# Two-layer block: S5 state-space scan, latent attention, product-key expert layers

A Trainium2 kernel in Tile, and a series of changes to it. Each change is traced through the code, then its result is given.

`s5_params` builds the discretised S5 parameters mostly on the Vector and GpSimd engines, while `ada` streams modulation weights through tag `row` into TensorE and writes `modT` and `mods`. `s5_input` scales and shifts the input tiles `u` in place. `s5_prep` then turns Kronecker products into the scan input `X` and the local kernels `kext`, `s5_scan` runs 95 recurrence steps on the Vector engine, and `s5_readout` multiplies `u`, `X` and `Mout` on TensorE. `merge` interleaves these generators by estimated time while the program is traced. Tracked dependencies between tile accesses order the engines, and the slot counts of the tags `k2`, `k4`, `k16`, `row` and `c5` bound how far work runs ahead.

## The inputs

The reference program's inputs, by name, type and shape:

~~~text
x: float32 [1, 512, 1024]
c: float32 [1, 1024]
ctx: float32 [1, 256, 1024]
c_ctx: float32 [1024]
ada_w: float32 [2, 1024, 6144]
ada_b: float32 [2, 6144]
ln_g: float32 [2, 2, 1024]
ln_b: float32 [2, 2, 1024]
s5_a_re: float32 [1, 2, 64, 64]
s5_a_im: float32 [1, 2, 64, 64]
s5_log_dt: float32 [1, 2, 64]
s5_b_re: float32 [1, 2, 64, 64, 16]
s5_b_im: float32 [1, 2, 64, 64, 16]
s5_c_re: float32 [1, 2, 64, 16, 64]
s5_c_im: float32 [1, 2, 64, 16, 64]
s5_d: float32 [1, 1024]
s5_w_glu: float32 [1, 1024, 1024]
s5_w_o: float32 [1, 1024, 1024]
mla_w_dq: float32 [1, 1024, 384]
mla_q_norm: float32 [1, 384]
mla_w_uq: float32 [1, 384, 1536]
mla_w_dkv: float32 [1, 1024, 320]
mla_kv_norm: float32 [1, 256]
mla_w_ukv: float32 [1, 256, 2048]
mla_w_o: float32 [1, 1024, 1024]
peer_w_q: float32 [2, 1024, 1024]
peer_keys: float32 [2, 8, 2, 128, 64]
peer_u: float32 [2, 16384, 1024]
peer_v: float32 [2, 16384, 1024]
~~~

## The kernel

This version passes the check below. Parts that the changes do not touch are left out, as marked.

~~~python
import math
from contextlib import ExitStack
import concourse.bass as bass
import concourse.tile as tile
from concourse import mybir
from concourse._compat import with_exitstack
from concourse.masks import make_identity
F32 = mybir.dt.float32
F32R = mybir.dt.float32r
BF16 = mybir.dt.bfloat16
I32 = mybir.dt.int32
U32 = mybir.dt.uint32
AF = mybir.ActivationFunctionType
ALU = mybir.AluOpType
AX = mybir.AxisListType
PSUM = bass.MemoryType.PSUM
DRAM = bass.MemoryType.DRAM
D = 1024
KD = 8
T_CTX = 256
T_LAT = 512
T = 768
NCH = 96
CH_CTX = 32
G = 64
ALPHA = 4.0 ** 0.25
LN_EPS = 1e-5
RMS_EPS = 1e-6
TWO_PI = 2.0 * math.pi
MAGIC = 12582912.0
NEXP = 16384
N4 = 20
N2 = 8
NC = 14
NROW = 5
NACT = 2
FA = 0.8
R0, R1 = 2.4, 3.0
A0, A1 = 40, 40
GA = 2
KB = 2
TP, TM, TS, TA = 4.7, 9.0, 1.05, 2.9
LA, LD = 3, 5
def dap(t, off, ap):
    return bass.AP(tensor=t.tensor, offset=t.offset + off, ap=ap)
def merge(*streams, side=()):
    clocks = [[0.0, n, s, n < len(streams)] for n, s in enumerate(streams + tuple(side))]
    while any(c[3] for c in clocks):
        c = min(clocks, key=lambda c: (c[0], c[1]))
        try:
            c[0] += next(c[2])
        except StopIteration:
            clocks.remove(c)
def drain(stream):
    for _ in stream:
        pass
def chain(*streams):
    for s in streams:
        yield from s
def pipeline(steps, ahead):
    got = []
    for n in range(len(steps) + ahead):
        if n < len(steps):
            got.append(steps[n][0]())
        if n >= ahead:
            yield steps[n - ahead][1](got[n - ahead])
            got[n - ahead] = None
def scaled(stream, f):
    for x in stream:
        yield x * f
class Net:
    def __init__(self, ctx, tc, a, out, dbg=None):
# ... lines 73 to 75 left out
        self.sb = ctx.enter_context(tc.tile_pool(name="sb", bufs=1))
        self.pp = ctx.enter_context(tc.tile_pool(name="ps", bufs=8, space=PSUM))
        self.dram = ctx.enter_context(tc.tile_pool(name="dram", bufs=1, space=DRAM))
        self.phases = ctx.enter_context(ExitStack())
        self.ident = self.sb.tile([128, 128], F32, name="ident")
        make_identity(nc, self.ident)
        self.iota128 = self.sb.tile([128, 128], F32, name="iota128")
        nc.gpsimd.iota(self.iota128, pattern=[[1, 128]], base=0, channel_multiplier=0, allow_small_or_imprecise_dtypes=True)
        self.iota16 = self.sb.tile([128, 16, 16], BF16, name="iota16")
        nc.gpsimd.iota(self.iota16, pattern=[[1, 16], [0, 16]], base=0, channel_multiplier=0,
                       allow_small_or_imprecise_dtypes=True)
        self.mods = self.dram.tile([2, 2, 6 * D], F32, name="mods")
        self.modT = [self.sb.tile([128, 2, 6, KD], F32, name=f"modT{l}") for l in range(2)]
        self.hd = [self.dram.tile([128, D], F32, name=f"hd{i}") for i in range(6)]
    def phase(self, name):
        self.phases.close()
        self.pool = self.phases.enter_context(self.tc.tile_pool(name=name, bufs=1, reuse_waits="tile"))
    def big(self, shape, name, dt=F32):
        return self.pool.tile(shape, dt, name=name)
    def spare(self, shape, name, dt=F32):
        return self.pool.tile(shape, dt, tag="spare", bufs=max(3, len(self.tiles)), name=name)
    def t16(self, shape, name, dt=F32):
        return self.sb.tile(shape, dt, tag="k16", bufs=2, name=name)
    def t4(self, shape, name, dt=F32):
        return self.sb.tile(shape, dt, tag="k4", bufs=N4, name=name)
    def row(self, shape, name, dt=F32):
        return self.sb.tile(shape, dt, tag="row", bufs=NROW, name=name)
    def t2(self, shape, name, dt=F32):
        return self.sb.tile(shape, dt, tag="k2", bufs=N2, name=name)
    def c5(self, shape, name, dt=F32):
        return self.sb.tile(shape, dt, tag="c5", bufs=NC, name=name)
    def sm(self, shape, name, dt=F32, bufs=2):
        return self.sb.tile(shape, dt, tag=name, bufs=bufs, name=name)
    def ps(self, shape, name):
        return self.pp.tile(shape, F32, tag="b", name=name)
    def dump(self, name, ap):
        if name in self.dbg:
            self.nc.sync.dma_start(out=self.dbg[name], in_=ap)
    def load(self, out, in_):
        self.nc.sync.dma_start(out=out, in_=in_)
    def row_bc(self, src, off, name, n=D, tile=None):
        t = (tile or self.t4)([128, n], name)
        self.load(t, dap(src, off, [[0, 128], [1, n]]))
        return t
    def mod_row(self, l, s, i):
        return self.row_bc(self.mods, (l * 2 + s) * 6 * D + i * D, "mrow")
    def ada_setup(self):
        nc = self.nc
        cc = self.sm([128, KD, 2], "cc", bufs=1)
        self.load(cc, self.a["cc"])
        self.par = self.t2([128, 3, 64], "par")
        self.load(self.par, self.a["s5_par"])
        self.sc = self.t2([128, KD, 32], "sc")
        nc.gpsimd.memset(self.sc, 0.0)
        nc.scalar.activation(out=self.sc[:, :, 0:2], in_=cc, func=AF.Silu)
    def ada(self, l, q):
        nc = self.nc
        ps = self.ps([128, 512], "ada_ps")
        for k in range(KD):
            for hf in range(2):
                w = self.row([128, D], "ada_wt")
                c0 = (2 * q + hf) * D
                self.load(w, self.a["ada_w"][l, k * 128:(k + 1) * 128, c0:c0 + D])
                for x in range(2):
                    g = 2 * hf + x
                    nc.tensor.matmul(out=ps[32 * g:32 * g + 32, :], lhsT=self.sc[:, k, :],
                                     rhs=w[:, x * 512:(x + 1) * 512], start=(k == 0), stop=(k == KD - 1))
                yield 1.5
            if k == KD - 2:
                bias = self.t2([128, 512], "abias")
                nc.gpsimd.memset(bias, 0.0)
                src = self.a["ada_b"]
                for g in range(4):
                    self.load(bias[32 * g:32 * g + 2, :],
                              bass.AP(tensor=src.tensor, offset=src.offset + l * 6 * D + q * 2 * D + g * 512,
                                      ap=[[0, 2], [1, 512]]))
        r = self.t2([128, 512], "ada_r")
        nc.vector.tensor_tensor(out=r, in0=ps, in1=bias, op=ALU.add)
        for g in range(4):
            self.load(dap(self.mods, l * 12 * D + q * 2 * D + g * 512, [[6 * D, 2], [1, 512]]), r[32 * g:32 * g + 2, :])
        tp = self.ps([128, 4, 128], "ada_tp")
        for b in range(4):
            nc.tensor.transpose(out=tp[:, b, :], in_=r[:, b * 128:(b + 1) * 128], identity=self.ident)
        nc.vector.tensor_copy(
            out=self.modT[l][:, :, 2 * q:2 * q + 2, :].rearrange("p s i (x b) -> p s (i x) b", x=2),
            in_=tp.rearrange("p b (g s) -> p s g b", g=4)[:, 0:2])
        lo = {0: 1, 1: None, 2: 0}[q]
        if lo is not None:
            o = self.modT[l][:, :, 2 * q + lo, :]
            nc.vector.tensor_scalar(out=o, in0=o, scalar1=1.0, scalar2=None, op0=ALU.add)
        yield 1.0
# ... lines 167 to 200 left out
    def transpose_to(self, dst, src, nblk):
        nc = self.nc
        for b0 in range(0, nblk, 4):
            n = min(4, nblk - b0)
            ps = self.ps([128, 4, 128], "tp_ps")
            for b in range(n):
                nc.tensor.transpose(out=ps[:, b, :], in_=src[:, (b0 + b) * 128:(b0 + b + 1) * 128], identity=self.ident)
            nc.scalar.copy(out=dst[:, b0:b0 + n, :], in_=ps[:, 0:n, :])
    def mod_transpose(self, h, l, s, i):
        nc = self.nc
        mT = self.t4([128, KD, 128], "mT")
        for k4 in range(2):
            tp = self.ps([128, 4, 128], "mt_ps")
            for k in range(4):
                nc.tensor.transpose(out=tp[:, k, :], in_=h[:, (k4 * 4 + k) * 128:(k4 * 4 + k + 1) * 128], identity=self.ident)
            for k in range(4):
                kk = k4 * 4 + k
# ... lines 218 to 220 left out
    def split(self, hi, lo, x, lo_eng):
        self.nc.scalar.copy(out=hi, in_=x)
        lo_eng.tensor_tensor(out=lo, in0=x, in1=hi.bitcast(F32), op=ALU.subtract)
    def exp_acc(self, out, x):
        V = self.nc.vector
        C = [128, 64]
        xc, k, r, half = (self.c5(C, f"ex_{n}") for n in ("x", "k", "r", "h"))
        V.tensor_scalar(out=xc, in0=x, scalar1=-87.3, scalar2=88.7, op0=ALU.max, op1=ALU.min)
        V.tensor_scalar(out=k, in0=xc, scalar1=1.4426950408889634, scalar2=MAGIC, op0=ALU.mult, op1=ALU.add)
        V.tensor_scalar(out=k, in0=k, scalar1=MAGIC, scalar2=None, op0=ALU.subtract)
        V.scalar_tensor_tensor(out=r, in0=k, scalar=-0.693359375, in1=xc, op0=ALU.mult, op1=ALU.add)
        V.scalar_tensor_tensor(out=r, in0=k, scalar=2.12194440e-4, in1=r, op0=ALU.mult, op1=ALU.add)
# ... lines 233 to 237 left out
        V.tensor_scalar(out=half, in0=k, scalar1=0.5, scalar2=MAGIC, op0=ALU.mult, op1=ALU.add)
        V.tensor_scalar(out=half, in0=half, scalar1=MAGIC, scalar2=None, op0=ALU.subtract)
        V.tensor_tensor(out=k, in0=k, in1=half, op=ALU.subtract)
        for e in (half, k):
            V.tensor_scalar(out=e, in0=e, scalar1=127.0, scalar2=8388608.0, op0=ALU.add, op1=ALU.mult)
            ei = self.c5(C, "ex_i", I32)
            V.tensor_copy(out=ei, in_=e)
            V.tensor_tensor(out=out, in0=out, in1=ei.bitcast(F32), op=ALU.mult)
    def sin_acc(self, out, x, shift):
        V = self.nc.vector
        C = [128, 64]
        k, r = self.c5(C, "sn_k"), self.c5(C, "sn_r")
        V.tensor_scalar(out=k, in0=x, scalar1=1.0 / TWO_PI, scalar2=shift / TWO_PI, op0=ALU.mult, op1=ALU.add)
        V.tensor_scalar(out=k, in0=k, scalar1=MAGIC, scalar2=None, op0=ALU.add)
        V.tensor_scalar(out=k, in0=k, scalar1=MAGIC, scalar2=None, op0=ALU.subtract)
        V.scalar_tensor_tensor(out=r, in0=k, scalar=-6.28125, in1=x, op0=ALU.mult, op1=ALU.add)
        V.scalar_tensor_tensor(out=r, in0=k, scalar=-1.9350051879882812e-3, in1=r, op0=ALU.mult, op1=ALU.add)
# ... lines 255 to 259 left out
    def s5_params(self):
        nc, a, par = self.nc, self.a, self.par
        V, GP = nc.vector, nc.gpsimd
        sel = self.t2([128, 2, 2, 64], "sel2")
        GP.tensor_copy(out=sel, in_=self.ident.rearrange("p (x q) -> p x q", x=2).unsqueeze(2).to_broadcast([128, 2, 2, 64]))
        self.sel = self.t4([128, 8, 8, 16], "sel")
        GP.tensor_copy(out=self.sel, in_=self.ident.rearrange("p (r c) -> p r c", r=8).unsqueeze(2)
                       .to_broadcast([128, 8, 8, 16]))
        ada = self.ada(0, 0)
        for _ in range(NROW):
            next(ada)
        Bt = [self.t4([128, 64, 16], f"Bt{r}") for r in range(2)]
        for r in range(2):
            self.load(Bt[r], a["s5_b"][:, r])
        for _ in range(2 * KD - NROW):
            next(ada)
        self.u = [self.t16([128, 32, NCH], f"u{x}") for x in range(2)]
        for x in range(2):
            self.load(self.u[x], a["xs"][:, x * 32:(x + 1) * 32, :])
        self.Ct = [[self.t4([128, 32, 2, 16], f"Ct{r}{d}") for d in range(2)] for r in range(2)]
        for r in range(2):
            for d in range(2):
                C = self.Ct[r][d]
                GP.memset(C, 0.0)
                for g2 in range(2):
                    rows = slice(g2 * 64, (g2 + 1) * 64)
                    self.load(C[rows, :, g2, :], a["s5_c"][rows, r, d * 32:(d + 1) * 32])
                if r:
                    nc.scalar.mul(C, C, -1.0)
        are, aim = par[:, 0, :], par[:, 1, :]
        def sm(name):
            return self.c5([128, 64], name)
        pw = self.pw = [self.t4([128, 9, 64], f"pw{r}") for r in range(2)]
        dt, x1, mag, cs, sn = sm("dt"), sm("x1"), sm("mag"), sm("cs"), sm("sn")
        self.exp_acc(dt, par[:, 2, :])
        V.tensor_tensor(out=x1, in0=aim, in1=dt, op=ALU.mult)
        self.sin_acc(cs, x1, math.pi / 2)
        self.sin_acc(sn, x1, 0.0)
        V.tensor_tensor(out=x1, in0=are, in1=dt, op=ALU.mult)
        self.exp_acc(mag, x1)
        GP.memset(pw[0][:, 0, :], 1.0)
        GP.memset(pw[1][:, 0, :], 0.0)
        V.tensor_tensor(out=pw[0][:, 1, :], in0=mag, in1=cs, op=ALU.mult)
        V.tensor_tensor(out=pw[1][:, 1, :], in0=mag, in1=sn, op=ALU.mult)
        nr, den, t1, t2, fr, fi = sm("nr"), sm("den"), sm("t1"), sm("t2"), sm("fr"), sm("fi")
        V.tensor_scalar(out=nr, in0=pw[0][:, 1, :], scalar1=1.0, scalar2=None, op0=ALU.subtract)
        ni = pw[1][:, 1, :]
        V.tensor_tensor(out=t1, in0=are, in1=are, op=ALU.mult)
# ... lines 308 to 315 left out
        V.tensor_tensor(out=t2, in0=nr, in1=aim, op=ALU.mult)
        V.tensor_tensor(out=t1, in0=t1, in1=t2, op=ALU.subtract)
        V.tensor_tensor(out=fi, in0=t1, in1=den, op=ALU.mult)
        w1, w2 = self.t2([128, 4, 64], "pw_w1"), self.t2([128, 4, 64], "pw_w2")
        for n in (1, 2, 4):
            lo_r, lo_i = pw[0][:, 1:1 + n, :], pw[1][:, 1:1 + n, :]
            br = pw[0][:, n:n + 1, :].to_broadcast([128, n, 64])
            bi = pw[1][:, n:n + 1, :].to_broadcast([128, n, 64])
            V.tensor_tensor(out=w1[:, 0:n, :], in0=lo_r, in1=br, op=ALU.mult)
            V.tensor_tensor(out=w2[:, 0:n, :], in0=lo_i, in1=bi, op=ALU.mult)
            V.tensor_tensor(out=pw[0][:, 1 + n:1 + 2 * n, :], in0=w1[:, 0:n, :], in1=w2[:, 0:n, :], op=ALU.subtract)
            V.tensor_tensor(out=w1[:, 0:n, :], in0=lo_r, in1=bi, op=ALU.mult)
            V.tensor_tensor(out=w2[:, 0:n, :], in0=lo_i, in1=br, op=ALU.mult)
            V.tensor_tensor(out=pw[1][:, 1 + n:1 + 2 * n, :], in0=w1[:, 0:n, :], in1=w2[:, 0:n, :], op=ALU.add)
        self.a8r = self.sm([128, 2, 2, 32], "a8r", bufs=1)
        self.a8i = self.sm([128, 2, 2, 32], "a8i", bufs=1)
        for r in range(2):
            V.tensor_copy(out=self.a8r[:, r].rearrange("p d g -> p (d g)"), in_=pw[0][:, 8, :])
        V.tensor_scalar(out=self.a8i[:, 0].rearrange("p d g -> p (d g)"), in0=pw[1][:, 8, :], scalar1=-1.0, scalar2=None,
                        op0=ALU.mult)
        V.tensor_copy(out=self.a8i[:, 1].rearrange("p d g -> p (d g)"), in_=pw[1][:, 8, :])
        self.pq = [self.t4([128, 8, 64, 2], f"pq{r}") for r in range(2)]
        for r in range(2):
            for g2 in range(2):
                ps = self.ps([128, 8, 64], "pq_ps")
                nc.tensor.matmul(out=ps, lhsT=sel[:, g2].rearrange("p h q -> p (h q)"), rhs=pw[r][:, 1:9, :], start=True, stop=True)
                nc.scalar.copy(out=self.pq[r][:, :, :, g2], in_=ps)
        frb = fr.unsqueeze(2).to_broadcast([128, 64, 16])
        fib = fi.unsqueeze(2).to_broadcast([128, 64, 16])
        fB = self.fB = [self.t4([128, 64, 16], f"fB{r}") for r in range(2)]
        for r, op in ((0, ALU.subtract), (1, ALU.add)):
            w3 = self.t4([128, 64, 16], "w3")
            E = (V, GP)[r]
            E.tensor_tensor(out=fB[r], in0=Bt[r], in1=frb, op=ALU.mult)
            E.tensor_tensor(out=w3, in0=Bt[1 - r], in1=fib, op=ALU.mult)
            E.tensor_tensor(out=fB[r], in0=fB[r], in1=w3, op=op)
        drain(ada)
        self.s5_input()
    def s5_input(self):
        nc = self.nc
        V, PE, GP = nc.vector, nc.tensor, nc.gpsimd
        mp = self.ps([128, 8, 2, 2, 8], "ms_ps")
        for r in range(8):
            PE.matmul(out=mp[:, r].rearrange("p s i k -> p (s i) k"), lhsT=self.sel[:, r].rearrange("p j c -> p (j c)"),
                      rhs=self.modT[0][:, :, 0:2, :], start=True, stop=True)
        ms = self.t2([128, 2, 2, 8, 8], "ms")
        for s in range(2):
            V.tensor_copy(out=ms[:, s], in_=mp[:, :, s].rearrange("p r i k -> p i k r"))
        for s in (1, 0):
            c0, n = ((CH_CTX, 64), (0, CH_CTX))[s]
            for x in range(2):
                us = self.u[x][:, :, c0:c0 + n]
                m = [ms[:, s, i, x * 4:(x + 1) * 4, :].rearrange("p k r -> p (k r)").unsqueeze(2).to_broadcast([128, 32, n])
                     for i in range(2)]
                E = (V, GP)[x]
                E.tensor_tensor(out=us, in0=us, in1=m[1], op=ALU.mult)
                E.tensor_tensor(out=us, in0=us, in1=m[0], op=ALU.add)
    def s5_prep(self):
        nc, a = self.nc, self.a
        V, S, GP, PE = nc.vector, nc.scalar, nc.gpsimd, nc.tensor
        pw, fB, Ct, X = self.pw, self.fB, self.Ct, self.X
        NB = 4
        sh = [128, NB, 8, 16]
        dm = self.t4([16, G, 16], "dm")
        src = a["s5_d"]
        self.load(dm, bass.AP(tensor=src.tensor, offset=src.offset, ap=[[0, 16], [16, G], [1, 16]]))
        GP.tensor_tensor(out=dm, in0=dm, in1=self.ident[0:16, 0:16].unsqueeze(1).to_broadcast([16, G, 16]), op=ALU.mult)
        q0 = self.t4([128, 32, 2, 16], "q0")
        ks = {}
        def krons(b):
            gs = slice(b * NB, (b + 1) * NB)
            fwd = b * NB < 32
            Q = self.t4([128, 2, NB, 8, 16], "Q")
            q = [Q[:, r, :, ::-1, :] if fwd else Q[:, r] for r in range(2)]
            p = [pw[r][:, 0:8, gs].rearrange("p k g -> p g k").unsqueeze(3).to_broadcast(sh) for r in range(2)]
            f = [fB[r][:, gs, :].unsqueeze(2).to_broadcast(sh) for r in range(2)]
            for r, op in ((0, ALU.subtract), (1, ALU.add)):
                tq = self.t2(sh, "tq")
                V.tensor_tensor(out=q[r], in0=p[0], in1=f[r], op=ALU.mult)
                V.tensor_tensor(out=tq, in0=p[1], in1=f[1 - r], op=ALU.mult)
                V.tensor_tensor(out=q[r], in0=q[r], in1=tq, op=op)
            if fwd:
                GP.tensor_copy(out=q0[:, gs].rearrange("p g r c -> p r g c"), in_=Q[:, :, :, 7, :])
            return Q
        def turn(b, Q):
            fwd = b * NB < 32
            if b * NB % 32 == 0:
                ks[0] = self.t4([128, 32, 2, 16], "ks")
            mi = self.t4([128, NB, 2, 128], "mi")
            for g1 in range(0, NB, 2):
                mt = self.ps([128, 2, 2, 128], "mt")
                for x in range(2):
                    for r in range(2):
                        PE.transpose(out=mt[:, x, r, :], in_=Q[:, r, g1 + x].rearrange("p j c -> p (j c)"), identity=self.ident)
                S.copy(out=mi[:, g1:g1 + 2], in_=mt)
            kp = self.ps([128, 2, NB, 2, 16], "kp")
# ... lines 412 to 424 left out
        def products(b, mi, kp, ks):
            fwd = b * NB < 32
            for g1 in range(0, NB, 2):
                dg = b * NB + g1
                bu = self.ps([128, 2, 2, NCH], "bu")
                for x in range(2):
                    gp = (dg + x) % 32
                    for r in range(2):
                        for g2 in range(2):
                            g = 2 * gp + g2
                            PE.matmul(out=bu[g2 * 64:(g2 + 1) * 64, x, r, :], lhsT=mi[:, g1 + x, r, g2 * 64:(g2 + 1) * 64],
                                      rhs=self.u[g // 32][:, g % 32, :], start=True, stop=True)
                moves = ((1, 0, 95),) if fwd else ((0, 1, 31), (95, 0, 1), (32, 33, 63))
                for to, of, n in moves:
                    S.copy(out=X[:, to:to + n, :, dg:dg + 2].rearrange("p s r x -> p x r s"), in_=bu[:, :, :, of:of + n])
            g0 = b * NB % 32
            V.tensor_copy(out=ks[:, g0:g0 + NB], in_=kp[:, 0])
            if not fwd:
                o = dm[:, 2 * g0:2 * (g0 + NB), :]
                V.tensor_tensor(out=o, in0=kp[0:16, 1].rearrange("p g x c -> p (g x) c"), in1=o, op=ALU.add)
            if (b + 1) * NB % 32 == 0:
                for j in range(8):
                    m = 14 - j if fwd else 7 - j
                    if m != 7:
                        self.load(dap(self.kext, m * 16, [[240, 16], [3840, G], [1, 16]]),
                                  ks[j * 16:(j + 1) * 16].rearrange("p g x c -> p (g x) c"))
        n = 64 // NB
        Qs, ts = {}, {}
        for b in range(n + KB + 1):
            if b < n:
                Qs[b] = krons(b)
            if 0 <= b - KB < n:
                ts[b - KB] = turn(b - KB, Qs.pop(b - KB))
            if b > KB:
                products(b - KB - 1, *ts.pop(b - KB - 1))
                yield TP
        self.load(dap(self.kext, 7 * 16, [[240, 16], [3840, G], [1, 16]]), dm)
    def s5_mout(self):
        GP = self.nc.gpsimd
        NB, pq = 4, self.pq
        sh = [128, 4, 8, 16]
        self.Mout = {}
        C = {}
        for d in range(2):
            for i in range(2):
                C[d, i] = self.t4([128, 32, 2, 16], f"cc{i}")
                self.load(C[d, i], self.a["s5_cc"][:, i, d * 32:(d + 1) * 32])
            GP.tensor_scalar(out=C[d, 0][64:128], in0=C[d, 0][64:128], scalar1=-1.0, scalar2=None, op0=ALU.mult)
            GP.tensor_scalar(out=C[d, 1], in0=C[d, 1], scalar1=-1.0, scalar2=None, op0=ALU.mult)
        for b in range(8):
            for d in range(2):
                M = self.Mout[d, b] = self.t4([128, NB, 2, 128], "Mout")
                for h in range(2):
                    g0 = b * NB + h * 2
                    mo = M[:, h * 2:h * 2 + 2].rearrange("p g x (j c) -> p (g x) j c", j=8)
                    if d:
                        mo = mo[:, :, ::-1, :]
                    p = [pq[r][:, :, d * 32 + g0:d * 32 + g0 + 2, :].rearrange("p k g x -> p (g x) k").unsqueeze(3)
                         .to_broadcast(sh) for r in range(2)]
                    c = [C[d, i][:, g0:g0 + 2].rearrange("p g x c -> p (g x) c").unsqueeze(2).to_broadcast(sh) for i in range(2)]
                    tq = self.t2(sh, "tqm")
                    GP.tensor_tensor(out=mo, in0=p[0], in1=c[0], op=ALU.mult)
                    GP.tensor_tensor(out=tq, in0=p[1], in1=c[1], op=ALU.mult)
                    GP.tensor_tensor(out=mo, in0=mo, in1=tq, op=ALU.add)
                yield TM
    def s5_scan(self):
        V, S, X = self.nc.vector, self.nc.scalar, self.X
        border = list(range(CH_CTX - 1, -1, -1)) + list(range(NCH - 1, CH_CTX - 1, -1))
        def at(i, swap=False):
            f, bk = i, border[i]
            return bass.AP(tensor=X.tensor, offset=X.offset + f * 128 + (64 if swap else 0),
                           ap=[[X.ap[0][0], 128], [-64 if swap else 64, 2], [(bk - f) * 128 + 32, 2], [1, 32]])
        def turn(c0, n, d):
            t = self.t2([128, 16, 32], "turn")
            x = X[:, c0:c0 + n, :, d * 32:(d + 1) * 32]
            S.copy(out=t[0:64, 0:n], in_=x[64:128, :, 0])
            S.copy(out=x[64:128, :, 0], in_=x[0:64, :, 1])
            S.copy(out=x[0:64, :, 1], in_=t[0:64, 0:n])
        for s in range(NCH - 1):
            w4, w5 = self.c5([128, 2, 2, 32], "w4"), self.c5([128, 2, 2, 32], "w5")
            V.tensor_tensor(out=w4, in0=at(s), in1=self.a8r, op=ALU.mult)
            V.tensor_tensor(out=w5, in0=at(s, True), in1=self.a8i, op=ALU.mult)
            V.tensor_tensor(out=w4, in0=w4, in1=at(s + 1), op=ALU.add)
            V.tensor_tensor(out=at(s + 1), in0=w4, in1=w5, op=ALU.add)
            if s % 16 == 15:
                turn(s - 15, 16, 0)
                turn(border[s], 16, 1)
            yield TS
        turn(NCH - 16, 16, 0)
        turn(border[-1], 16, 1)
    def s5_readout(self, mout):
        nc = self.nc
        V, S, PE = nc.vector, nc.scalar, nc.tensor
        X = self.X
        self.yT = {1: [], 0: []}
        def kernels(fb):
            Tt = self.t4([128, 8, 128], "Tt")
            for j in range(8):
                self.load(Tt[j * 16:(j + 1) * 16], dap(self.kext, fb * 8 * 3840 + (7 - j) * 16, [[240, 16], [3840, 8], [1, 128]]))
            return Tt
        def products(fb, Tt):
            while (1, fb) not in self.Mout:
                next(mout)
            yp = [self.ps([NCH, 4, 128], f"yp{g2}") for g2 in range(2)]
            for gi in range(8):
                g = fb * 8 + gi
                gp, g2 = g // 2, g % 2
                o = yp[g2][:, gi // 2, :]
                PE.matmul(out=o, lhsT=self.u[g // 32][:, g % 32, :], rhs=Tt[:, gi, :], start=True, stop=False)
                for d in range(2):
                    dg = d * 32 + gp
                    PE.matmul(out=o, lhsT=X[:, :, g2, dg], rhs=self.Mout[d, fb][:, gp % 4, g2, :], start=False, stop=(d == 1))
            Y = self.t4([NCH, 8, 8, 16], "Y")
            for g2 in range(2):
                S.activation(out=Y[:, :, g2::2, :].rearrange("p j g c -> p g j c"),
                             in_=yp[g2].rearrange("p g (j c) -> p g j c", j=8), func=AF.Gelu)
            return Y
        def turn(fb, Y):
            if fb % 4 == 0:
                self.yT[1].append(self.t4([128, 4, T_CTX], "yc"))
            if fb % 2 == 0:
                self.yT[0].append(self.t4([128, 2, T_LAT], "yl"))
            yc = self.yT[1][-1][:, fb % 4, :].rearrange("p (c j) -> p j c", j=8)
            yl = self.yT[0][-1][:, fb % 2, :].rearrange("p (c j) -> p j c", j=8)
            for j4 in range(2):
                tp = self.ps([128, 4, NCH], "ytp")
                for j in range(4):
                    PE.transpose(out=tp[:, j, :], in_=Y[:, j4 * 4 + j].rearrange("p g c -> p (g c)"),
                                 identity=self.ident[0:NCH, 0:NCH])
                V.tensor_copy(out=yc[:, j4 * 4:j4 * 4 + 4, :], in_=tp[:, :, 0:CH_CTX])
                V.tensor_copy(out=yl[:, j4 * 4:j4 * 4 + 4, :], in_=tp[:, :, CH_CTX:NCH])
        Y = None
        Tt = kernels(0)
        yield 0.0
        for fb in range(KD):
            nxt = kernels(fb + 1) if fb + 1 < KD else None
            last, Y = Y, products(fb, Tt)
            Tt = nxt
            if last is not None:
                turn(fb - 1, last)
            yield 8.0
        turn(KD - 1, Y)
    def load_w(self, src, name, n=D):
        r = []
        for k in range(KD):
            t = self.t4([128, n], name)
            self.load(t, src[k * 128:(k + 1) * 128, :])
            r.append(t)
        return r
    def y_tile(self, ti, k):
        s = 1 if ti < 2 else 0
        per = (2, 4)[s]
        r0 = (ti - 2) * 128 if ti >= 2 else ti * 128
        return self.yT[s][k // per][:, k % per, r0:r0 + 128]
# ... lines 579 to 605 left out
        self.layer_norm(h, t, lng, lnb)
    def load_w16(self, src):
        r = []
        for x in range(2):
            t = self.t16([128, 4, D], "wo")
            for k in range(4):
                kk = 4 * x + k
                self.load(t[:, k, :], src[kk * 128:(kk + 1) * 128, :])
                r.append(t[:, k, :])
        return r
    def s5_layer(self, dense, gather):
        nc, a = self.nc, self.a
        self.ada_setup()
        self.kext = self.dram.tile([G, 16, 15, 16], F32, name="kext")
        self.s5_params()
        self.phase("s5")
        self.X = self.big([128, NCH, 2, 64], "X")
        nc.gpsimd.memset(self.X[:, 0, :, 0:32], 0.0)
        nc.gpsimd.memset(self.X[:, CH_CTX - 1, :, 32:64], 0.0)
        merge(self.s5_prep(), scaled(self.ada(1, 2), TA))
        rest = chain(self.ada(0, 1), self.ada(0, 2), self.ada(1, 0), self.ada(1, 1))
        mout = self.s5_mout()
        readout = self.s5_readout(mout)
        next(readout)
        merge(self.s5_scan(), side=(mout, rest))
        merge(readout, rest)
        self.phase("glu")
        wg = []
        for k in range(KD):
            wg.append(self.big([128, D], f"wg{k}"))
            self.load(wg[k], a["s5_w_glu"][k * 128:(k + 1) * 128, :])
        wo = self.load_w16(a["s5_w_o"])
        self.peer_setup(0, dense, gather)
        def rows(s, tile):
            return [self.row_bc(self.mods, s * 6 * D + 2 * D, "m2", tile=tile), self.row_bc(a["ln_g"], 0, "lng", tile=tile),
                    self.row_bc(a["ln_b"], 0, "lnb", tile=tile)]
        def out(ti, r):
            h = self.t4([128, D], "h")
            self.load(h, a["ctx"][0, ti * 128:(ti + 1) * 128, :] if ti < 2 else a["x"][0, (ti - 2) * 128:(ti - 1) * 128, :])
            self.residual(h, lambda k: self.y_tile(ti, k), lambda k: wo[k], *r)
            self.load(self.hd[ti], h)
            self.dump(f"h1_{ti}", h)
            return h
# ... lines 649 to 668 left out
        self.aheads = self.ahead(0, A0, 6)
        merge(scaled(tiles(), FA), chain(*(self.route(ti) for ti in range(6))), side=(self.aheads,))
    def peer_setup(self, l, dense, gather):
        self.keysT = self.t4([128, 8, 128], "keysT")
        self.load(self.keysT, self.a["peer_keysT"][l])
        self.tiles, self.gathered = dense, gather
        self.qT, self.m, self.gat, self.routed = {}, {}, {}, {}
        self.gm = self.dram.tile([16, 128, len(dense), 4, 8, 32], F32, name=f"gm{l}")
    def peer_memory(self, l):
        self.phase(f"peer{l}")
        self.Hs = self.big([128, 2, KD, len(self.tiles) * 128], "Hs", F32R)
    def route_in(self, l, ti, h):
        nc = self.nc
        PE, S = nc.tensor, nc.scalar
# ... lines 683 to 688 left out
        else:
            m = self.m[ti] = self.t4([128, D], "m")
            for k4 in range(2):
                tp = self.ps([128, 4, 128], "m_ps")
                for k in range(4):
                    PE.transpose(out=tp[:, k, :], in_=mT[:, k4 * 4 + k, :], identity=self.ident)
                S.copy(out=m[:, k4 * 512:(k4 + 1) * 512], in_=tp)
        qp = [self.ps([128, 4, 128], "qp") for _ in range(2)]
# ... lines 697 to 706 left out
    def route(self, ti):
        nc = self.nc
        V, S, PE, GP = nc.vector, nc.scalar, nc.tensor, nc.gpsimd
# ... lines 710 to 716 left out
        def top16(vals, idx, row, w):
            tmp = self.c5([128, 128], "tk_tmp")[:, 0:w]
            V.max(out=vals[:, 0:8], in_=row)
            V.max_index(out=idx[:, 0:8], in_max=vals[:, 0:8], in_values=row)
            V.match_replace(out=tmp, in_to_replace=vals[:, 0:8], in_values=row, imm_value=-3.0e38)
            V.max(out=vals[:, 8:16], in_=tmp)
            V.max_index(out=idx[:, 8:16], in_max=vals[:, 8:16], in_values=tmp)
        for h4 in range(2):
# ... lines 725 to 733 left out
            for hh in range(4):
                for s in range(2):
                    top16(sv[:, s, h4 * 4 + hh, :], si[:, s, h4 * 4 + hh, :], sc[:, s, hh, :], 128)
                    yield 1.0
        sib = self.c5([128, 2, 8, 16], "sib", BF16)
        V.tensor_copy(out=sib, in_=si)
        cand = self.t4([128, 8, 80], "cand")
        V.tensor_tensor(out=cand[:, :, 0:16], in0=sv[:, 1], in1=sv[:, 0, :, 0:1].to_broadcast([128, 8, 16]), op=ALU.add)
        V.tensor_tensor(out=cand[:, :, 16:72].rearrange("p h (a b) -> p h a b", a=7),
                        in0=sv[:, 1, :, 0:8].unsqueeze(2).to_broadcast([128, 8, 7, 8]),
                        in1=sv[:, 0, :, 1:8].unsqueeze(3).to_broadcast([128, 8, 7, 8]), op=ALU.add)
        V.tensor_tensor(out=cand[:, :, 72:80], in0=sv[:, 0, :, 8:16], in1=sv[:, 1, :, 0:1].to_broadcast([128, 8, 8]),
                        op=ALU.add)
        yield 1.0
# ... lines 748 to 755 left out
        gt = gate.rearrange("p (h k) -> p h k", h=8)
        V.tensor_tensor(out=gt, in0=cv, in1=cv[:, :, 0:1].to_broadcast([128, 8, 16]), op=ALU.subtract)
        S.activation(out=gate, in_=gate, func=AF.Exp)
        gs = self.sm([128, 8], "gs")
        V.tensor_reduce(out=gs, in_=gt, op=ALU.add, axis=AX.X)
        V.reciprocal(out=gs, in_=gs)
        V.tensor_tensor(out=gt, in0=gt, in1=gs.unsqueeze(2).to_broadcast([128, 8, 16]), op=ALU.mult)
        w3 = self.t2([128, 4, 128], "rw3")
        vi, wi, vf, wf = w3[:, 0].bitcast(U32), w3[:, 1].bitcast(U32), w3[:, 2], w3[:, 3]
        t1, t2 = w2[:, 2], w2[:, 3]
        V.tensor_scalar(out=vi, in0=ci, scalar1=3, scalar2=None, op0=ALU.logical_shift_right)
        V.tensor_scalar(out=wi, in0=ci, scalar1=7, scalar2=None, op0=ALU.bitwise_and)
        V.tensor_copy(out=vf, in_=vi)
        V.tensor_copy(out=wf, in_=wi)
        ab = self.c5([128, 2, 128], "ab", BF16)
        V.scalar_tensor_tensor(out=t1, in0=vf, scalar=9.0, in1=wf, op0=ALU.is_equal, op1=ALU.mult)
        V.tensor_scalar(out=t2, in0=vf, scalar1=1.0, scalar2=0.0, op0=ALU.subtract, op1=ALU.max)
        V.tensor_tensor(out=ab[:, 0, :], in0=t1, in1=t2, op=ALU.add)
        V.tensor_scalar(out=t1, in0=vf, scalar1=1.0, scalar2=8.0, op0=ALU.is_equal, op1=ALU.mult)
# ... lines 775 to 779 left out
        for s in range(2):
            V.tensor_tensor(out=oh[s], in0=self.iota16.unsqueeze(1).to_broadcast(full),
                            in1=ab[:, s, :].rearrange("p (h k) -> p h k", h=8).unsqueeze(2).to_broadcast(full), op=ALU.is_equal)
            GP.tensor_tensor(out=oh[s], in0=oh[s], in1=sib[:, s].unsqueeze(3).to_broadcast(full), op=ALU.mult)
        for s in range(2):
            for n in (8, 4, 2):
# ... lines 786 to 788 left out
        if dense:
            self.routed[ti] = rt
            return
        idx = self.c5([128, 128], "idx", I32)
        V.scalar_tensor_tensor(out=idx, in0=ii[:, 0, :], scalar=128.0, in1=ii[:, 1, :], op0=ALU.mult, op1=ALU.add)
        gk = self.c5([128, 128], "gk")
        V.tensor_copy(out=gk, in_=gate)
        self.gat[ti] = self.m[ti], gk, idx
    def gate_matrix(self, ti, n_act=NACT):
        nc = self.nc
        V, S, PE, GP = nc.vector, nc.scalar, nc.tensor, nc.gpsimd
# ... lines 800 to 802 left out
        for x in range(3):
            PE.transpose(out=tp[:, x, :], in_=rt[:, x, :], identity=self.ident)
        iT = self.t2([128, 4, 128], "iT")
        S.copy(out=iT[:, 0:3], in_=tp)
        S.mul(out=iT[:, 3], in_=tp[:, 0], mul=-1.0)
        nt = gm.shape[2]
        stages = {}
        def one_hots(q):
            t0 = q * 8
            ts = slice(t0, t0 + 8)
            sh = [128, 8, 128]
            o2 = self.t4(sh, "o2")
            V.tensor_tensor(out=o2, in0=self.iota128.unsqueeze(1).to_broadcast(sh),
                            in1=iT[:, 1, ts].unsqueeze(2).to_broadcast(sh), op=ALU.is_equal)
# ... lines 817 to 828 left out
        def products(q, o):
            tg, qq = q // 4, q % 4
            if qq == 0:
                stages[tg] = self.t16([128, 128, 32], "stage")
            stage = stages[tg]
            for t4 in range(2):
                gp = self.ps([128, 4, 128], "g_ps")
                for t in range(4):
                    PE.matmul(out=gp[:, t, :], lhsT=o[1][:, t4 * 4 + t, :], rhs=o[0][:, t4 * 4 + t, :], start=True, stop=True)
                c = qq * 8 + t4 * 4
                S.copy(out=stage[:, :, c:c + 4].rearrange("p i t -> p t i"), in_=gp)
            if qq == 3:
                nc.scalar.dma_start(out=dap(gm, (di * 4 + tg) * 256, [[nt * 1024, 128], [128 * nt * 1024, 16], [1, 256]]),
                                    in_=stage.rearrange("p (s i) t -> p s (i t)", s=16))
            return 2.0
        yield from pipeline([(lambda q=q: one_hots(q), lambda o, q=q: products(q, o)) for q in range(16)], GA)
    def dense_u_prep(self, l, b, lo_eng):
        U = self.t4([128, KD, 128], "U")
        self.load(U, self.a["peer_uT"][l, b])
        Uh, Ul = self.t4([128, KD, 128], "Uh", F32R), self.t4([128, KD, 128], "Ul", F32R)
        self.split(Uh, Ul, U, lo_eng)
        return Uh, Ul
    def dense_u(self, Us):
        PE, S = self.nc.tensor, self.nc.scalar
        TD = len(self.tiles) * 128
# ... lines 854 to 863 left out
    def ahead(self, l, n, n_tiles):
        NT = len(self.tiles)
        self.n_ahead = n
        self.ged = self.dram.tile([n, 128, NT * 128], F32, name=f"ged{l}")
        def work(b, Us):
            self.nc.scalar.dma_start(out=self.ged[b], in_=self.dense_u(Us))
            return 5.2 * NT / 4
# ... lines 871 to 874 left out
    def dense(self, l):
        nc, a = self.nc, self.a
        V, S, GP, PE = nc.vector, nc.scalar, nc.gpsimd, nc.tensor
        NT = len(self.tiles)
        TD = NT * 128
        SB = 8
        NS = 128 // SB
        oacc = self.oacc = [self.spare([128, D], f"oacc{d}") for d in range(NT)]
        Gt, A, acc = {}, {}, {}
        def prep_g(sb):
            Gt[sb] = self.t16([128, NT, 4, 8, 32], "Gt")
            self.load(Gt[sb], self.gm[sb])
# ... lines 887 to 894 left out
        def work_u(b, x):
            ge = x if b < self.n_ahead else self.dense_u(x)
            gv = ge.rearrange("p (d g t) -> p d g t", d=NT, g=4)
            V.tensor_tensor(out=gv, in0=gv, in1=Gt[b // SB][:, :, :, b % SB, :], op=ALU.mult)
            A[b] = self.t4([128, 2, TD], "A", F32R)
            self.split(A[b][:, 0], A[b][:, 1], ge, V)
            return 0.0 if b < self.n_ahead else 5.2 * NT / 4
        def prep_v(b, hf):
            W = self.t2([128, 512], "W")
            self.load(W, a["peer_v"][l * NEXP + b * 128:l * NEXP + (b + 1) * 128, hf * 512:(hf + 1) * 512])
            Ws = self.t4([128, 2, 512], "Ws", F32R)
            self.split(Ws[:, 0], Ws[:, 1], W, V)
            return Ws
# ... lines 908 to 924 left out
        def step_u(b):
            return lambda: prep_u(b), lambda x: work_u(b, x)
        def step_v(b, hf):
            return lambda: prep_v(b, hf), lambda x: work_v(b, hf, x)
# ... lines 929 to 940 left out
    def gather(self, l, row_time):
        nc, a = self.nc, self.a
        V, S, GP = nc.vector, nc.scalar, nc.gpsimd
# ... lines 944 to 951 left out
                def fetch(k):
                    r = self.row([128, D], "row")
                    GP.indirect_dma_start(out=r, out_offset=None, in_=tab,
                                          in_offset=bass.IndirectOffsetOnAxis(ap=ik[:, k:k + 1], axis=0),
                                          element_offset=l * NEXP * D)
                    return r
# ... lines 958 to 974 left out
    def peer_out(self, l, ti, f):
        a = self.a
        V = self.nc.vector
# ... lines 978 to 988 left out
    def peer(self, l):
        merge(chain(*(self.gate_matrix(ti) for ti in self.tiles)), self.aheads, side=(self.gathering,))
        merge(self.dense(l), self.gathering)
        for d, ti in enumerate(self.tiles):
            self.dump(f"f{l}_{ti}", self.oacc[d])
            self.peer_out(l, ti, self.oacc[d])
    def mla(self, dense, gather):
        nc, a = self.nc, self.a
        V, S, PE, GP = nc.vector, nc.scalar, nc.tensor, nc.gpsimd
# ... lines 998 to 1057 left out
        W = self.big([128, 12288], "mla_w")
# ... lines 1059 to 1169 left out
    def run(self):
        self.s5_layer([2, 3, 4, 5], [0, 1])
        self.peer(0)
        self.mla([2, 3, 4], [5])
        self.peer(1)
@with_exitstack
def block_kernel(ctx: ExitStack, tc: tile.TileContext, args, out, dbg=None):
    Net(ctx, tc, args, out, dbg).run()
# ... lines 1178 to 1192 left out
    def st(x):
        x = x.reshape((2, 32, 2, 64) + x.shape[3:])
        x = np.moveaxis(x, (2, 3), (0, 1))
        return x.reshape((128, 64) + x.shape[4:])
# ... lines 1197 to 1220 left out
def kernel(**inputs):
# ... lines 1222 to 1227 left out
    for name, arr in layouts(inputs).items():
        arrays[f"in_{name}"] = arr
        args[name] = nc.dram_tensor(f"in_{name}", arr.shape, _mybir.dt.from_np(arr.dtype), kind="ExternalInput").ap()
    out = nc.dram_tensor("out_0", (1, T_LAT, D), F32, kind="ExternalOutput").ap()
# ... lines 1232 to 1236 left out
~~~

## The check

Each version is built for the chip and then run in the instruction-level simulator with its race detector on. The run must end, and the outputs must be finite and agree with the reference within bounds. A version can fail by a data race (a PSUM bank conflict among them), a semaphore race, a deadlock, NaN or inf, wrong values, a read of memory that it has not written, or a refusal by the build. The simulator fills memory that was never written with NaN and refuses most reads of bytes that still belong to an earlier tile. Tile gives a tile its slot at its first write; tiles of one tag take their slots in the order in which the code first writes them, while other ready work may be reordered; a deadlock over slots is found when the kernel is built.

## Change 1, to the kernel above

~~~diff
--- before.py
+++ after.py
@@ -349,8 +349,7 @@
             E.tensor_tensor(out=fB[r], in0=Bt[r], in1=frb, op=ALU.mult)
             E.tensor_tensor(out=w3, in0=Bt[1 - r], in1=fib, op=ALU.mult)
             E.tensor_tensor(out=fB[r], in0=fB[r], in1=w3, op=op)
-        drain(ada)
-        self.s5_input()
+        self.ada0 = ada
     def s5_input(self):
         nc = self.nc
         V, PE, GP = nc.vector, nc.tensor, nc.gpsimd
@@ -358,14 +357,14 @@
         for r in range(8):
             PE.matmul(out=mp[:, r].rearrange("p s i k -> p (s i) k"), lhsT=self.sel[:, r].rearrange("p j c -> p (j c)"),
                       rhs=self.modT[0][:, :, 0:2, :], start=True, stop=True)
-        ms = self.t2([128, 2, 2, 8, 8], "ms")
+        ms = [self.c5([128, 2, 8, 8], "ms") for s in range(2)]
         for s in range(2):
-            V.tensor_copy(out=ms[:, s], in_=mp[:, :, s].rearrange("p r i k -> p i k r"))
+            V.tensor_copy(out=ms[s], in_=mp[:, :, s].rearrange("p r i k -> p i k r"))
         for s in (1, 0):
             c0, n = ((CH_CTX, 64), (0, CH_CTX))[s]
             for x in range(2):
                 us = self.u[x][:, :, c0:c0 + n]
-                m = [ms[:, s, i, x * 4:(x + 1) * 4, :].rearrange("p k r -> p (k r)").unsqueeze(2).to_broadcast([128, 32, n])
+                m = [ms[s][:, i, x * 4:(x + 1) * 4, :].rearrange("p k r -> p (k r)").unsqueeze(2).to_broadcast([128, 32, n])
                      for i in range(2)]
                 E = (V, GP)[x]
                 E.tensor_tensor(out=us, in0=us, in1=m[1], op=ALU.mult)
@@ -389,11 +388,12 @@
             q = [Q[:, r, :, ::-1, :] if fwd else Q[:, r] for r in range(2)]
             p = [pw[r][:, 0:8, gs].rearrange("p k g -> p g k").unsqueeze(3).to_broadcast(sh) for r in range(2)]
             f = [fB[r][:, gs, :].unsqueeze(2).to_broadcast(sh) for r in range(2)]
+            tq = [self.t2(sh, "tq") for _ in range(2)]
+            for r in range(2):
+                V.tensor_tensor(out=q[r], in0=p[0], in1=f[r], op=ALU.mult)
+                V.tensor_tensor(out=tq[r], in0=p[1], in1=f[1 - r], op=ALU.mult)
             for r, op in ((0, ALU.subtract), (1, ALU.add)):
-                tq = self.t2(sh, "tq")
-                V.tensor_tensor(out=q[r], in0=p[0], in1=f[r], op=ALU.mult)
-                V.tensor_tensor(out=tq, in0=p[1], in1=f[1 - r], op=ALU.mult)
-                V.tensor_tensor(out=q[r], in0=q[r], in1=tq, op=op)
+                V.tensor_tensor(out=q[r], in0=q[r], in1=tq[r], op=op)
             if fwd:
                 GP.tensor_copy(out=q0[:, gs].rearrange("p g r c -> p r g c"), in_=Q[:, :, :, 7, :])
             return Q
@@ -451,6 +451,9 @@
         n = 64 // NB
         Qs, ts = {}, {}
         for b in range(n + KB + 1):
+            if b == KB:
+                drain(self.ada0)
+                self.s5_input()
             if b < n:
                 Qs[b] = krons(b)
             if 0 <= b - KB < n:
~~~

The change defers the rest of `ada(0, 0)` and `s5_input` to `b == KB` in `s5_prep`, splits `ms` into two `c5` tiles, and gives `krons` two `tq` tiles written before either is combined. Two things are to be checked: whether the `k2` slots suffice for the `tq` pairs beside the held `abias` and later `ada_r`, and whether `u` is modulated before `products` reads it.

Tag `k2` has `N2 = 8` slots. Its first writes run `par`, `sc`, `sel2`, `abias`, `pw_w1`, `pw_w2` and the two `tq` of `krons(0)`, which makes eight. The two `tq` of `krons(1)` and then `ada_r` follow. `par`, `sel2`, `pw_w1` and `pw_w2` are read inside `s5_params`, and each `tq[r]` is last read by the combine of its own `krons`, so none of these releases waits for a `k2` tile beyond the first eight or, for a `tq`, beyond its own `krons`. Only `sc` and, until `ada_r`, `abias` stay. Six slots remain for pairs of `tq` and for `ada_r`.

`s5_params` calls `next(ada)` 5 + 11 = 16 times, which issues every weight matmul and the `abias` loads. `drain(self.ada0)` at `b == KB`, which is `b = 2`, issues the tail that writes `modT[0]`. `s5_input` then modulates columns 0–31 and 32–95 of both `u` tiles, each once. `krons` does not read `u`. `products` is first called at `b = 3`, so its matmuls with `rhs=self.u[g // 32][:, g % 32, :]` depend on those writes and read modulated data.

Verdict: it passes the check.

Result: the version passed the check.

## Change 2, on top of change 1

~~~diff
--- before.py
+++ after.py
@@ -558,7 +558,6 @@
                 V.tensor_copy(out=yl[:, j4 * 4:j4 * 4 + 4, :], in_=tp[:, :, CH_CTX:NCH])
         Y = None
         Tt = kernels(0)
-        yield 0.0
         for fb in range(KD):
             nxt = kernels(fb + 1) if fb + 1 < KD else None
             last, Y = Y, products(fb, Tt)
@@ -621,17 +620,20 @@
         self.ada_setup()
         self.kext = self.dram.tile([G, 16, 15, 16], F32, name="kext")
         self.s5_params()
+        drain(self.ada(0, 0))
+        self.u = [self.t16([128, 32, NCH], f"u{x}") for x in range(2)]
+        for x in range(2):
+            self.load(self.u[x], a["xs"][:, x * 32:(x + 1) * 32, :])
+        self.s5_input()
         self.phase("s5")
         self.X = self.big([128, NCH, 2, 64], "X")
         nc.gpsimd.memset(self.X[:, 0, :, 0:32], 0.0)
         nc.gpsimd.memset(self.X[:, CH_CTX - 1, :, 32:64], 0.0)
-        merge(self.s5_prep(), scaled(self.ada(1, 2), TA))
-        rest = chain(self.ada(0, 1), self.ada(0, 2), self.ada(1, 0), self.ada(1, 1))
+        merge(self.s5_prep(), chain(self.ada(0, 1), self.ada(0, 2)))
+        rest = chain(self.ada(1, 0), self.ada(1, 1), self.ada(1, 2))
         mout = self.s5_mout()
-        readout = self.s5_readout(mout)
-        next(readout)
         merge(self.s5_scan(), side=(mout, rest))
-        merge(readout, rest)
+        merge(self.s5_readout(mout), rest)
         self.phase("glu")
         wg = []
         for k in range(KD):
~~~

The change runs a fresh `ada(0, 0)`, reloads `u` and calls `s5_input` in `s5_layer`, regroups the other `ada` streams, and starts `s5_readout` only after the scan. Two things are to be checked: whether the first `Tt`, now written after the `Mout` tiles traced during the scan, obtains a `k4` slot, and whether `u` is modulated exactly once before `products` in `s5_prep` reads it.

`s5_scan` yields `TS = 1.05` 95 times and ends at clock 99.75. `s5_mout` yields `TM = 9.0` once per `Mout` tile, so its steps at 0, 9, …, 99 trace 12 tiles. With two `pq` and four `cc` tiles they hold 18 of the `N4 = 20` slots of `k4`. `Tt` for `fb = 0` and `fb = 1` take the other two, and the matmuls of `products(0)` free one `Tt` and two `Mout` before `Y` is written. This place holds.

In the version it starts from, `s5_prep` runs `drain(self.ada0)` and `self.s5_input()` at `b == KB`. The diff keeps those lines and adds another `self.s5_input()` in `s5_layer`, on the reloaded `u`. Each call multiplies `us` by `m[1]` and adds `m[0]` in place. The drained tail rewrites `modT[0]` by a copy before it adds 1.0, so both calls use equal factors.

At `b = 3`, `products` therefore reads `(x * m1 + m0) * m1 + m0`. `s5_readout` uses the same `u` as `lhsT`. Every access is ordered and finite, but the output values are wrong.

Verdict: it gives wrong values.

Result: the version gave wrong values.

~~~text
output 0 (1, 512, 1024): relative error 4.395e-01 (under 2e-2 is asked for); farthest at (0, 1, 90): 3.028892993927002 for -3.2352511882781982
~~~

## Change 3, to the kernel above

~~~diff
--- before.py
+++ after.py
@@ -285,7 +285,9 @@
                     rows = slice(g2 * 64, (g2 + 1) * 64)
                     self.load(C[rows, :, g2, :], a["s5_c"][rows, r, d * 32:(d + 1) * 32])
                 if r:
-                    nc.scalar.mul(C, C, -1.0)
+                    GP.tensor_scalar(out=C, in0=C, scalar1=-1.0, scalar2=None, op0=ALU.mult)
+        sel = self.t2([128, 2, 2, 64], "sel2")
+        GP.tensor_copy(out=sel, in_=self.ident.rearrange("p (x q) -> p x q", x=2).unsqueeze(2).to_broadcast([128, 2, 2, 64]))
         are, aim = par[:, 0, :], par[:, 1, :]
         def sm(name):
             return self.c5([128, 64], name)
@@ -343,20 +345,21 @@
         frb = fr.unsqueeze(2).to_broadcast([128, 64, 16])
         fib = fi.unsqueeze(2).to_broadcast([128, 64, 16])
         fB = self.fB = [self.t4([128, 64, 16], f"fB{r}") for r in range(2)]
-        for r, op in ((0, ALU.subtract), (1, ALU.add)):
-            w3 = self.t4([128, 64, 16], "w3")
-            E = (V, GP)[r]
-            E.tensor_tensor(out=fB[r], in0=Bt[r], in1=frb, op=ALU.mult)
-            E.tensor_tensor(out=w3, in0=Bt[1 - r], in1=fib, op=ALU.mult)
-            E.tensor_tensor(out=fB[r], in0=fB[r], in1=w3, op=op)
-        drain(ada)
-        self.s5_input()
+        w3 = self.t4([128, 64, 16], "w3")
+        V.tensor_tensor(out=fB[0], in0=Bt[0], in1=frb, op=ALU.mult)
+        V.tensor_tensor(out=w3, in0=Bt[1], in1=fib, op=ALU.mult)
+        V.tensor_tensor(out=fB[0], in0=fB[0], in1=w3, op=ALU.subtract)
+        V.tensor_tensor(out=fB[1], in0=Bt[1], in1=frb, op=ALU.mult)
+        V.tensor_tensor(out=w3, in0=Bt[0], in1=fib, op=ALU.mult)
+        V.tensor_tensor(out=fB[1], in0=fB[1], in1=w3, op=ALU.add)
     def s5_input(self):
         nc = self.nc
         V, PE, GP = nc.vector, nc.tensor, nc.gpsimd
+        sel = self.t4([128, 8, 8, 16], "sel")
+        GP.tensor_copy(out=sel, in_=self.ident.rearrange("p (r c) -> p r c", r=8).unsqueeze(2).to_broadcast([128, 8, 8, 16]))
         mp = self.ps([128, 8, 2, 2, 8], "ms_ps")
         for r in range(8):
-            PE.matmul(out=mp[:, r].rearrange("p s i k -> p (s i) k"), lhsT=self.sel[:, r].rearrange("p j c -> p (j c)"),
+            PE.matmul(out=mp[:, r].rearrange("p s i k -> p (s i) k"), lhsT=sel[:, r].rearrange("p j c -> p (j c)"),
                       rhs=self.modT[0][:, :, 0:2, :], start=True, stop=True)
         ms = self.t2([128, 2, 2, 8, 8], "ms")
         for s in range(2):
~~~

The change negates `C` on GpSimd, writes another `sel2`, builds `fB` on the Vector engine with one `w3`, builds `sel` inside `s5_input`, and drops the closing `drain(ada)` and `self.s5_input()` from `s5_params`. Two things are to be checked: whether `w3` is read for `fB[0]` before it is overwritten for `fB[1]`, and whether `u` is modulated before `s5_prep` reads it.

All six `fB` instructions now run on `V` with one `w3`. The first `w3` holds `Bt[1]` times `fib` and is read by the `ALU.subtract` into `fB[0]`. Only after that does the code write `w3` again, with `Bt[0]` times `fib`, for the `ALU.add` into `fB[1]`. The second write carries a tracked write-after-read dependency on the subtract, and both formulas match the earlier loop. This place holds.

`s5_params` loads `xs` into `self.u` and now ends after `fB[1]`. The removed lines were `drain(ada)` and `self.s5_input()`. `s5_layer` goes from `self.s5_params()` through `self.phase("s5")` and the two memsets of `X` straight to `merge(self.s5_prep(), ...)`, and no line of that stretch modulates `u`.

`products` thus feeds TensorE the raw input as `rhs=self.u[g // 32][:, g % 32, :]`, without the factor `m[1]` or the term `m[0]`, and `s5_readout` takes the same raw tiles as `lhsT`. The undrained tail also leaves `modT[0][:, :, 0:2, :]` unwritten, but the missing `s5_input` was its reader, so wrong finite values come out.

Verdict: it gives wrong values.

Result: the version gave wrong values.

~~~text
output 0 (1, 512, 1024): relative error 4.035e-01 (under 2e-2 is asked for); farthest at (0, 462, 136): 3.4162204265594482 for -1.7186875343322754
~~~

## Change 4, to the kernel above

~~~diff
--- before.py
+++ after.py
@@ -555,7 +555,6 @@
                 V.tensor_copy(out=yl[:, j4 * 4:j4 * 4 + 4, :], in_=tp[:, :, CH_CTX:NCH])
         Y = None
         Tt = kernels(0)
-        yield 0.0
         for fb in range(KD):
             nxt = kernels(fb + 1) if fb + 1 < KD else None
             last, Y = Y, products(fb, Tt)
@@ -618,17 +617,20 @@
         self.ada_setup()
         self.kext = self.dram.tile([G, 16, 15, 16], F32, name="kext")
         self.s5_params()
+        drain(self.ada(0, 0))
+        self.u = [self.t16([128, 32, NCH], f"u{x}") for x in range(2)]
+        for x in range(2):
+            self.load(self.u[x], a["xs"][:, x * 32:(x + 1) * 32, :])
+        self.s5_input()
         self.phase("s5")
         self.X = self.big([128, NCH, 2, 64], "X")
         nc.gpsimd.memset(self.X[:, 0, :, 0:32], 0.0)
         nc.gpsimd.memset(self.X[:, CH_CTX - 1, :, 32:64], 0.0)
-        merge(self.s5_prep(), scaled(self.ada(1, 2), TA))
-        rest = chain(self.ada(0, 1), self.ada(0, 2), self.ada(1, 0), self.ada(1, 1))
+        merge(self.s5_prep(), chain(self.ada(0, 1), self.ada(0, 2)))
+        rest = chain(self.ada(1, 0), self.ada(1, 1), self.ada(1, 2))
         mout = self.s5_mout()
-        readout = self.s5_readout(mout)
-        next(readout)
         merge(self.s5_scan(), side=(mout, rest))
-        merge(readout, rest)
+        merge(self.s5_readout(mout), rest)
         self.phase("glu")
         wg = []
         for k in range(KD):
~~~

The change runs `ada(0, 0)` a second time, loads new `u` tiles and calls `s5_input` again in `s5_layer`, regroups the other `ada` streams, and starts `s5_readout` after the scan. Two things are to be checked: whether the `u` that `s5_prep` reads carries the modulation exactly once, and whether `Tt`, now first written after the scan's `Mout` tiles, obtains a `k4` slot.

In this code `s5_params` still ends with `drain(ada)` and `self.s5_input()`, so the first `u` pair is modulated there, and `s5_prep` contains no call of `s5_input`. The two `k16` slots are free once those in-place writes end, and the new `u0` and `u1` take them with raw `xs`. The repeated `ada(0, 0)` copies `tp` over entries 0 and 1 of `modT[0]` before it adds 1.0, so the scale carries a single 1.0. The added `s5_input` modulates columns 0–31 and 32–95 of the new tiles once each. `self.u` names these tiles, so `products` depends on those writes and reads one modulation.

For `Tt`, `s5_scan` ends at clock 95 × 1.05 = 99.75, and `s5_mout` steps at 0, 9, …, 99, which traces 12 `Mout` tiles. Two `pq` and four `cc` tiles bring `k4` to 18 of `N4 = 20`. `Tt` for `fb = 0` and `fb = 1` fill it, and `products(0)` frees one `Tt` and two `Mout` before `Y`. The last four `Mout` are traced from `fb = 6` on, after the first twelve are consumed.

Verdict: it passes the check.

Result: the version passed the check.
